# A change to a kernel

A Trainium2 kernel in Tile for eight cores. Each change is traced through the code before it is run; then its result is given, and at the end why.

## The inputs

From the reference program:

~~~python
D_MODEL = 1024
BATCH = 1
SEQ = 512
DEPTH = 1
PLE_DIM = 256
EPS = 1e-6
SSD_HEADDIM = 64
SSD_INNER = D_MODEL
SSD_HEADS = SSD_INNER // SSD_HEADDIM
SSD_GROUPS = 2
SSD_STATE = 128
SSD_CONV = 4
SSD_CHUNK = 128
SSD_CONV_CH = SSD_INNER + 2 * SSD_GROUPS * SSD_STATE
CONF_CH = D_MODEL
CONF_KERNEL = 31
OFF_XBC = SSD_INNER
OFF_DT = OFF_XBC + SSD_CONV_CH
OFF_GLU = OFF_DT + SSD_HEADS
OFF_GATE = OFF_GLU + 2 * CONF_CH
N_IN = OFF_GATE + 2 * D_MODEL
N_GROUPS = 4
EXPERTS_PER_GROUP = 8
N_EXPERTS = N_GROUPS * EXPERTS_PER_GROUP
TOP_K = 2
D_EXPERT = 512
MOE_BLOCK = 256
kernel_name = 'hybrid_ssd_conformer_hmoe_block'
~~~

The reference program's inputs, by name, type and shape, before any split over the cores:

~~~text
x: bfloat16 [1, 512, 1024]
p: bfloat16 [1, 1, 512, 256]
norm_mix_g: bfloat16 [1, 1024]
w_in: bfloat16 [1, 1024, 6672]
ssd_conv_w: bfloat16 [1, 4, 1536]
ssd_conv_b: bfloat16 [1, 1536]
ssd_dt_bias: bfloat16 [1, 16]
ssd_a_log: bfloat16 [1, 16]
ssd_d: bfloat16 [1, 16]
ssd_norm_g: bfloat16 [1, 1024]
w_ssd_out: bfloat16 [1, 1024, 1024]
conf_dw_w: bfloat16 [1, 31, 1024]
conf_dw_b: bfloat16 [1, 1024]
conf_ln_g: bfloat16 [1, 1024]
conf_ln_b: bfloat16 [1, 1024]
w_conf_out: bfloat16 [1, 1024, 1024]
w_o: bfloat16 [1, 1024, 1024]
norm_ffn_g: bfloat16 [1, 1024]
router_group_w: bfloat16 [1, 1024, 4]
router_group_b: bfloat16 [1, 4]
router_expert_w: bfloat16 [1, 1024, 32]
router_expert_b: bfloat16 [1, 32]
expert_w_gate: bfloat16 [1, 32, 1024, 512]
expert_w_up: bfloat16 [1, 32, 1024, 512]
expert_w_down: bfloat16 [1, 32, 512, 1024]
norm_ple_g: bfloat16 [1, 1024]
w_ple_gate: bfloat16 [1, 1024, 1024]
w_ple_proj: bfloat16 [1, 256, 1024]
final_norm_g: bfloat16 [1024]
~~~

## The kernel

This version passes the check below. Parts that the changes do not touch are left out, as marked.

~~~python
from contextlib import ExitStack
import numpy as np
import concourse.bass as bass
from concourse import mybir
from concourse.libnrt import ArmIdentity
from concourse.replica_groups import get_dma_mask_from_physical
BF = mybir.dt.bfloat16
F16 = mybir.dt.float16
F32 = mybir.dt.float32
I32 = mybir.dt.int32
U32 = mybir.dt.uint32
AF = mybir.ActivationFunctionType
OP = mybir.AluOpType
AX = mybir.AxisListType
SH = ("core_a", "core_b", "hbm")
EPS = 1e-6
CAP = 96
SX = 2.0 ** -6
SC = 2.0 ** -4
SY = 2.0 ** -8
NE = 4
PIECES = [(0, 2), (2, 2), (4, 2), (6, 1), (7, 1)]
ORDER = [0, 3, 1, 2]
ARMS = 512
NTH = -(-512 // CAP) - 1
NPE, NDV, NPO = 24, 6, 1
def input_shard_spec():
    return {
        "p": (None, None, SH, None),
        "expert_w_gate": (None, SH, None, None),
        "expert_w_up": (None, SH, None, None),
        "expert_w_down": (None, SH, None, None),
    }
def kernel(tc, ins, outs):
    nc = tc.nc
    V, A, P, T, S = nc.vector, nc.scalar, nc.gpsimd, nc.tensor, nc.sync
    GR = [list(range(8))]
    with ExitStack() as es:
# ... lines 39 to 41 left out
        SZ = {BF: 2, F16: 2, F32: 4, I32: 4, U32: 4}
        def al(name, shape, dt, at=None):
            n = SZ[dt]
            for s in shape[1:]:
                n *= s
            n = (n + 31) // 32 * 32
            if at is None:
                off = cur[0]
                cur[0] += n
            else:
                off = at[0]
                at[0] += n
            return sb.tile(shape, dt, name=name, offset=off)
        def acc(name="acc"):
            return ps.tile([128, 512], F32, name=name, tag="acc", bufs=4)
        def tpt(dt, name="tp"):
            return ps.tile([128, 1024], dt, name=name, tag="tp", bufs=2)
        def smt(name="sm"):
            return ps.tile([128, 512], F32, name=name, tag="sm", bufs=2)
# ... lines 61 to 67 left out
        U = [al(f"U{i}", [128, 4, 512], F16) for i in range(2)]
        UG = al("UG", [128, 4, 32], F16)
# ... lines 70 to 75 left out
        fsrc = [al(f"fsrc{i}", [64, 256], BF) for i in range(4)]
        idb = al("idb", [128, 128], BF)
        idh = al("idh", [128, 128], F16)
        id32 = al("id32", [128, 128], F32)
# ... lines 80 to 90 left out
        vrow = al("vrow", [8, 128], BF)
        vrow2 = al("vrow2", [48, 128], BF)
        vecs = al("vecs", [128, 56], F32)
        crow = al("crow", [32, 128], BF)
        crow2 = al("crow2", [25, 128], BF)
        cvec = al("cvec", [128, 32], F32)
        svec = al("svec", [128, 25], F32)
        gexp = al("gexp", [128, 6, 8, 64], BF)
# ... lines 99 to 120 left out
        NW = ["ga", "gb", "xs", "z"]
# ... lines 122 to 141 left out
        E = al("E", [128, 4, 2, 128], F16)
# ... lines 143 to 169 left out
        ytmp = al("ytmp", [128, 512], F32)
        cvh = al("cvh", [128, 31], F32)
        rbp = al("rbp", [128, 516], F32)
        rbc = rbp[:, 4:516]
# ... lines 174 to 181 left out
        ) as cc:
# ... lines 183 to 189 left out
            def sel(out, src, pat, op, base, cm):
                P.affine_select(out=out[:], in_=src[:], pattern=pat, compare_op=op, fill=0.0, base=base, channel_multiplier=cm)
            sel(idb, onb, [[1, 128]], OP.is_equal, 0, -1)
            sel(id32, on32, [[1, 128]], OP.is_equal, 0, -1)
            sel(tri32, on32, [[1, 128]], OP.is_ge, 0, -1)
# ... lines 195 to 207 left out
            D = S.dma_start
# ... lines 209 to 213 left out
            col = {
                "z": pid * 128, "xs": pid * 128 + 1024,
                "ga": pid * 128 + 2576, "gb": pid * 128 + 3600,
            }
            bulk = []
            def chain(d, depth):
                if len(bulk) >= depth:
                    tc.add_manual_dep(d.ins, bulk[-depth].ins.name, mybir.DependencyInfo(mybir.DependencyClass.Sync, mybir.DependencyReason.DATA), reason="throttle")
                bulk.append(d)
            depth = [4]
            def ld(out, in_):
                chain(S.dma_start(out=out, in_=in_), depth[0])
            def lw(n):
                chain(D(out=win[n][:], in_=w[:, :, bass.ds(col[n], 128)]), 6)
            pidp = P.partition_id()
            Q = P.dma_start
            Q(out=crow[0:31, :], in_=ins["conf_dw_w"][0][:, bass.ds(pidp * 128, 128)])
            Q(out=crow[31:32, :], in_=ins["conf_dw_b"][0:1, bass.ds(pidp * 128, 128)])
            Q(out=dtb[:], in_=ins["ssd_dt_bias"][0:1, bass.ds(pidp * 2, 2)].to_broadcast([128, 2]))
            Q(out=alog[:], in_=ins["ssd_a_log"][0:1, bass.ds(pidp * 2, 2)].to_broadcast([128, 2]))
            Q(out=crow2[0:4, :], in_=ins["ssd_conv_w"][0][:, bass.ds(pidp * 128, 128)])
            Q(out=crow2[20:21, :], in_=ins["ssd_conv_b"][0:1, bass.ds(pidp * 128, 128)])
            Q(out=crow2[21:25, :], in_=ins["ssd_conv_b"][0, 1024:1536].rearrange("(b c) -> b c", c=128))
            lw("xs")
            D(out=wdt[:], in_=w[:, :, bass.ds(pid * 2 + 2560, 2)])
            lw("gb")
            for b in range(4):
                D(out=crow2[4 + b * 4:8 + b * 4, :], in_=ins["ssd_conv_w"][0][:, 1024 + b * 128:1152 + b * 128])
            lw("ga")
            for hh in range(2):
                chain(D(out=wbc[:, hh * 4:hh * 4 + 4, :], in_=w[:, hh * 4:hh * 4 + 4, 2048:2560]), 6)
            lw("z")
            for h in range(2):
# ... lines 247 to 250 left out
            def kv(ap):
                return ap.rearrange("(k p) n -> p k n", p=128)
            for wt, n in [(wco, "w_conf_out"), (wso, "w_ssd_out"), (woo, "w_o")]:
                for hh in range(8):
                    ld(wt[:, hh:hh + 1, :], kv(ins[n][0])[:, hh:hh + 1, :])
            ld(wrb[:, :, 0:4], kv(ins["router_group_w"][0]))
            ld(wrb[:, :, 8:40], kv(ins["router_expert_w"][0]))
            def lexp(e, tl):
                for tt, n, kk in zip(tl, ["expert_w_gate", "expert_w_up", "expert_w_down"], [8, 8, 4]):
                    src = kv(ins[n][0, e])
                    for hh in range(4):
                        sl = slice(hh * kk // 4, (hh + 1) * kk // 4)
                        ld(tt[:, sl, :], src[:, sl, :])
            lexp(0, wexp[0])
            def after(b, a):
                tc.add_manual_dep(b.ins, a.ins.name, mybir.DependencyInfo(mybir.DependencyClass.Sync, mybir.DependencyReason.DATA), reason="order")
            def pw_half(out, in_):
                return P.tensor_tensor(out, in_, half[0:in_.shape[0], 0:in_.shape[1]], OP.pow)
            wsrc_ = [wsrc[:]]
            wu_ = acc("wu")
            def warm(n, dep=None):
                for i in range(n):
                    wi = T.matmul(wu_[:], lhsT=idb[:], rhs=wsrc_[0], start=True, stop=True)
                    if dep is not None:
                        after(wi, dep)
                        dep = None
            warm(4)
            pv = acc("pv")
            pvb = pv[:].bitcast(BF)
            T.transpose(pvb[:, 0:8], vrow[:], idb[0:8, 0:8])
            A.copy(vecs[:, 0:8], pvb[:, 0:8])
            def stat(t):
                if t % 2 == 0:
                    return A.activation(jnk[:], xt[t], AF.Square, scale=1.0 / 32.0, accum_out=ss[:, t:t + 1])
                return V.scalar_tensor_tensor(jnk2[:], xt[t], 1.0 / 1024.0, xt[t], OP.mult, OP.mult, accum_out=ss[:, t:t + 1])
            xp = [ps.tile([128, 1024], BF, name="xp", tag=("tp", "sm")[i // 2], bufs=2) for i in range(4)]
            for t in range(4):
                if t < 2:
                    stat(t)
                for k in range(8):
                    T.transpose(xp[k // 2][:, (k % 2) * 512 + t * 128:(k % 2) * 512 + (t + 1) * 128], xt[t][:, k * 128:(k + 1) * 128], idb[:])
            for k in range(8):
                src = xp[k // 2][:, (k % 2) * 512:(k % 2) * 512 + 512]
                if k % 2:
                    uv = V.tensor_scalar(uT[k], src, vecs[:, k:k + 1], None, OP.mult)
                else:
                    ua = A.activation(uT[k], src, AF.Copy, scale=vecs[:, k:k + 1])
            st2 = stat(2)
            after(st2, ua)
            after(stat(3), uv)
            P.tensor_scalar(ss[:], ss[:], EPS, None, OP.add)
            pwx = pw_half(rst[:], ss[:])
            def pd(out, in_):
                after(P.dma_start(out=out, in_=in_), pwx)
            for i, n in enumerate(["ssd_norm_g", "conf_ln_g", "conf_ln_b"]):
                pd(out=vrow2[i * 8:(i + 1) * 8, :], in_=ins[n][0].rearrange("(c p) -> c p", p=128))
            for i, n in enumerate(["norm_ffn_g", "norm_ple_g"]):
                pd(out=vrow2[24 + i * 8:32 + i * 8, :], in_=ins[n][0].rearrange("(c p) -> c p", p=128))
            pd(out=vrow2[40:48, :], in_=ins["final_norm_g"].rearrange("(c p) -> c p", p=128))
            small = [
                (rbias[:, 0:4], ins["router_group_b"][0:1, :].to_broadcast([64, 4])),
                (rbias[:, 8:40], ins["router_expert_b"][0:1, :].to_broadcast([64, 32])),
            ]
            for o_, i_ in small:
                pd(out=o_, in_=i_)
            V.tensor_copy(rsh[:], rst[:])
            V.tensor_tensor(rsl[:], rst[:], rsh[:], OP.subtract)
            V.memset(onm[:], 1.0 / 1024.0)
            P.tensor_copy(idh[:], id32[:])
            P.tensor_scalar(trs[:], tri32[:], SC, None, OP.mult)
            P.tensor_copy(iotac[:], iotaci[:])
            P.tensor_copy(iota32[:], iota32i[:])
            pc = smt()
            pcb = pc[:].bitcast(BF)
            T.transpose(pcb[:, 0:32], crow[:], idb[0:32, 0:32])
            A.copy(cvec[:], pcb[:, 0:32])
            A.activation(cvh[:], cvec[:, 0:31], AF.Copy, scale=0.5)
            eai = A.activation(ea[:], alog[:], AF.Exp)
            after(eai, st2)
            lastm = [None]
            def proj(names, dep=None):
                o = {n: acc() for n in names}
                for k in range(8):
                    for n in names:
                        mi = T.matmul(o[n][:], lhsT=win[n][:, k, :], rhs=uT[k], start=(k == 0), stop=(k == 7))
                        lastm[0] = mi
                        if dep is not None:
                            after(mi, dep)
                            dep = None
                return o
            dgc0 = []
            for k in range(NPE):
                if k % 5 > 2:
                    di = P.tensor_scalar(dgc[:, k, :], idb[:], cvh[:, k:k + 1], None, OP.mult)
                else:
                    di = A.activation(dgc[:, k, :], idb[:], AF.Copy, scale=cvh[:, k:k + 1])
                dgc0.append(di)
            o1 = proj(["xs"])
            dps = smt()
            for t in range(4):
                for k in range(8):
                    T.matmul(dps[:, t * 2:t * 2 + 2], lhsT=uT[k][:, t * 128:(t + 1) * 128], rhs=wdt[:, k, :], start=(k == 0), stop=(k == 7))
            o2 = proj(["gb"], lastm[0])
            rb = acc("rb")
            for t in range(4):
                for part in (rsh, rsl):
                    T.matmul(rb[:, t * 128:(t + 1) * 128], lhsT=part[:, t:t + 1].to_broadcast([128, 128]), rhs=idb[:], start=(part is rsh), stop=(part is rsl))
            rbi = A.copy(rbc, rb[:])
            V.tensor_tensor(xpad[:, 3:515], o1["xs"][:], rbc, OP.mult)
            V.tensor_tensor(dtp[:], dps[:, 0:8].rearrange("p (c h) -> p c h", h=2), rst[:].unsqueeze(2).to_broadcast([128, 4, 2]), OP.mult)
            V.tensor_tensor(dtp[:], dtp[:], dtb[:].unsqueeze(1).to_broadcast([128, 4, 2]), OP.add)
            A.activation(dtv[:], dtp[:], AF.Softplus)
            V.scalar_tensor_tensor(dta[:], dtv[:], -1.0, ea[:].unsqueeze(1).to_broadcast([128, 4, 2]), OP.mult, OP.mult)
            V.tensor_scalar(dtsc[:], dtv[:], SX, None, OP.mult)
            V.tensor_scalar(dskf[:], dsk[:], SX * SC, None, OP.mult)
            dfl = dta[:].rearrange("p c h -> p (c h)")
            V.tensor_copy(dth[:], dfl)
            V.tensor_tensor(dtl[:], dfl, dth[:], OP.subtract)
            sp = smt()
            T.matmul(sp[:, 0:8], lhsT=trib[:], rhs=dth[:], start=True, stop=False)
            T.matmul(sp[:, 0:8], lhsT=trib[:], rhs=dtl[:], start=False, stop=True)
            V.tensor_copy(acol[:], sp[:, 0:8])
            for cp in range(2):
                sg = ps.tile([128, 512], F32, name="acs", tag="tp", bufs=2)
                for j in range(4):
                    for part in (dth, dtl):
                        T.matmul(sg[:, j * 128:(j + 1) * 128], lhsT=part[:, cp * 4 + j:cp * 4 + j + 1].to_broadcast([128, 128]), rhs=trib[:], start=(part is dth), stop=(part is dtl))
                for j in range(4):
                    sgi = V.tensor_scalar(sgm[:, cp * 4 + j, :], sg[:, j * 128:(j + 1) * 128], acol[:, cp * 4 + j:cp * 4 + j + 1], 0.0, OP.subtract, OP.min)
                sv = sg[:].rearrange("p (c h l) -> p c h l", c=2, h=2)
                A.activation(cdec[:, cp * 2:cp * 2 + 2].unsqueeze(3), sv[:, :, :, 127:128], AF.Exp)
                if cp == 0:
                    A.activation(Ea[:, 0], sv[:, 1], AF.Exp)
                else:
                    A.activation(Ea[:, 1:3], sv, AF.Exp)
                last_exp = A.activation(E[:, cp * 2:cp * 2 + 2, :, :], sgm[:, cp * 4:cp * 4 + 4].rearrange("p (c h) l -> p c h l", h=2), AF.Exp)
            for k, di in enumerate(dgc0):
                after(di, last_exp if k % 5 <= 2 else pwx)
            o2.update(proj(["ga"]))
            V.tensor_tensor(raw[:], o2["gb"][:], rbc, OP.mult)
            thi = A.activation(thg[:], raw[:], AF.Tanh, scale=0.5)
            for k in range(8, NPE):
                if k % 5 <= 2:
                    after(dgc0[k], thi)
            V.tensor_tensor(gar[:], o2["ga"][:], rbc, OP.mult)
            V.scalar_tensor_tensor(gpad[:, 30:542], thg[:], 1.0, gar[:], OP.add, OP.mult)
            pc2 = smt()
            pcb2 = pc2[:].bitcast(BF)
            T.transpose(pcb2[:, 0:25], crow2[:], idb[0:25, 0:25])
            V.tensor_copy(svec[:], pcb2[:, 0:25])
            for k in range(4):
                V.tensor_scalar(dgs[:, k, :], idb[:], svec[:, k:k + 1], None, OP.mult)
            bcp = acc("bcp")
            bcpv = bcp[:, 0:268].rearrange("p (b t) -> p b t", b=4)
            for b in range(4):
                for k in range(8):
                    T.matmul(bcpv[:, b], lhsT=wbc[:, k, b * 128:(b + 1) * 128], rhs=uTp[k][:, bass.ds(pidT * 64 + 1, 67)], start=(k == 0), stop=(k == 7))
            def tap(eng, dst, k, first):
                if first:
                    eng.tensor_scalar(dst[:], gpad[:, k:k + 512], cvh[:, k:k + 1], None, OP.mult)
                else:
                    eng.scalar_tensor_tensor(dst[:], gpad[:, k:k + 512], cvh[:, k:k + 1], dst[:], OP.mult, OP.add)
            for k in range(NPE + NDV, 31):
                tap(P, cvp, k, k == NPE + NDV)
            after(V.tensor_tensor(bcr[:, :, 0:67], bcpv, rbp[:, bass.ds(pidv * 64 + 1, 67)].unsqueeze(1).to_broadcast([128, 4, 67]), OP.mult), sgi)
            for b in range(4):
                V.tensor_scalar(bcv[:, b], bcr[:, b, 0:64], svec[:, 4 + b * 4:5 + b * 4], None, OP.mult)
                for k in range(1, 4):
                    V.scalar_tensor_tensor(bcv[:, b], bcr[:, b, k:k + 64], svec[:, 4 + b * 4 + k:5 + b * 4 + k], bcv[:, b], OP.mult, OP.add)
            cv = acc("cv")
            for k in range(4):
                T.matmul(cv[:], lhsT=dgs[:, k, :], rhs=xpad[:, k:k + 512], start=(k == 0), stop=(k == 3))
            for b in range(4):
                sil = A.activation(sendB[:, b % 2 * 4:b % 2 * 4 + 4, b // 2, :], bcv[:, b].unsqueeze(1).to_broadcast([128, 4, 64]), AF.Silu, bias=svec[:, 21 + b:22 + b])
                after(sil, last_exp)
            inc = cc.remote_dma_broadcast_einops(recvB[:], sendB[:], remote_sem=sB, rearrange="R p S k f -> S p k R f")
            cc.wait_inc(sB, inc, acquire=[recvB[:]])
            after(A.activation(xsT[:], cv[:], AF.Silu, bias=svec[:, 20:21]), last_exp)
            o4 = proj(["z"])
            A.copy(raw[:], o4["z"][:])
            P.tensor_tensor(raw[:], raw[:], rbc, OP.mult)
            after(A.activation(sz[:], raw[:], AF.Silu), last_exp)
            cvc = acc("cvc")
            def conv(lo, hi):
                for k in range(lo, hi):
                    T.matmul(cvc[:], lhsT=dgc[:, k, :], rhs=gpad[:, k:k + 512], start=(k == 0), stop=(k == NPE - 1))
            def gate(i):
                og = proj([("g1", "g2")[i]])
                r = (raw, thg)[i]
                A.copy(r[:], og[("g1", "g2")[i]][:])
                P.tensor_tensor(r[:], r[:], rbc, OP.mult)
                gti = A.activation(sendG[:, :, i, :], r[:].rearrange("p (s t) -> p s t", s=8), AF.Tanh, scale=0.5)
                return gti
            pv2_ = tpt(BF)
            T.transpose(pv2_[:, 0:48], vrow2[:], idb[0:48, 0:48])
            A.copy(vecs[:, 8:56], pv2_[:, 0:48])
            for i, r in enumerate([1, 4, 5, 6, 2, 3]):
                P.tensor_copy(gexp[:, i], vecs[:, r * 8:r * 8 + 8].unsqueeze(2).to_broadcast([128, 8, 64]))
            tpx = tpt(BF)
            for k in range(8):
                T.transpose(tpx[:, k * 64:(k + 1) * 64], xown[:, k * 128:(k + 1) * 128], idb[0:64, 0:64])
            A.copy(xTo[:].rearrange("p c t -> p (c t)"), tpx[:, 0:512])
            tpp = tpt(BF)
            for k in range(2):
                T.transpose(tpp[:, k * 64:(k + 1) * 64], pown[:, k * 128:(k + 1) * 128], idb[0:64, 0:64])
            A.copy(pT[:].rearrange("p c t -> p (c t)"), tpp[:, 0:128])
            conv(0, NPE // 2)
            BT, CT = [recvB[:, i].rearrange("p r f -> p (r f)") for i in range(2)]
            tx = tpt(F16)
            for c in range(4):
                T.transpose(tx[:, c * 128:(c + 1) * 128], xsT[:, c * 128:(c + 1) * 128], idh[:])
            V.tensor_tensor(
                xdt[:].rearrange("p c h q -> p (c h) q"), tx[:, 0:512].rearrange("p (j q) -> p j q", q=64),
                dtsc[:].rearrange("p c h -> p (c h)").unsqueeze(2).to_broadcast([128, 8, 64]), OP.mult)
            V.tensor_tensor(
                xde[:].rearrange("p c h q -> p (c h) q"), xdt[:].rearrange("p c h q -> p (c h) q"),
                E[:, :, :, 127:128].rearrange("p c h o -> p (c h) o").to_broadcast([128, 8, 64]), OP.mult)
            conv(NPE // 2, NPE)
            for k in range(NPE, NPE + NDV):
                tap(V, cvd, k, k == NPE)
            V.tensor_tensor(cvd[:], cvd[:], cvp[:], OP.add)
            V.scalar_tensor_tensor(sendC[:].rearrange("p s t -> p (s t)"), cvc[:], cvec[:, 31:32], cvd[:], OP.add, OP.add)
            inc = cc.remote_dma_broadcast_einops(recvC[:], sendC[:], remote_sem=sC, rearrange="R p S f -> S p R f")
            cc.wait_inc(sC, inc, acquire=[recvC[:]])
            tb = tpt(F16)
            for c in range(3):
                T.transpose(tb[:, c * 128:(c + 1) * 128], BT[:, c * 128:(c + 1) * 128], idh[:])
            A.copy(Bt[:, 0:3, :], tb[:, 0:384].rearrange("p (c n) -> p c n", c=3))
            cb = acc("cb")
            for c in range(4):
                T.matmul(cb[:, c * 128:(c + 1) * 128], lhsT=BT[:, c * 128:(c + 1) * 128], rhs=CT[:, c * 128:(c + 1) * 128], start=True, stop=True)
            V.tensor_tensor(cbm[:], cb[:].rearrange("p (c l) -> p c l", c=4), trs[:].unsqueeze(1).to_broadcast([128, 4, 128]), OP.mult)
            for h in range(2):
                V.tensor_tensor(Mm[:, :, h, :], E[:, :, h, :], cbm[:], OP.mult)
                V.scalar_tensor_tensor(Ct[:, :, h, :], Ea[:, :, h, :], SC, CT[:, 128:512].rearrange("p (c l) -> p c l", c=3), OP.mult, OP.mult)
            gate(0)
            st = smt()
            for c in range(3):
                T.matmul(st[:, c * 128:(c + 1) * 128], lhsT=Bt[:, c, :], rhs=xde[:, c].rearrange("p h q -> p (h q)"), start=True, stop=True)
            V.tensor_copy(stf[:, 0, :], st[:, 0:128])
            for c in range(1, 3):
                for h in range(2):
                    hs = slice(h * 64, h * 64 + 64)
                    V.scalar_tensor_tensor(stf[:, c, hs], stf[:, c - 1, hs], cdec[:, c, h:h + 1], st[:, c * 128 + h * 64:c * 128 + h * 64 + 64], OP.mult, OP.add)
            V.tensor_copy(prevs[:], stf[:])
            yy = [ry[0]]
            F = lambda n, dt=F32, shape=None: al(n, shape or [128, 8, 64], dt, at=yy)
            xc = F("xc"); xg = F("xg"); xc2 = F("xc2", BF); tln = F("tln"); cact = F("cact", F16)
            ysq = F("ysq", BF); yg = F("yg", F16)
            gs1 = F("gs1"); m1 = F("m1"); m2 = F("m2"); mix = F("mix", F16)
            assert yy[0] - ry[0] <= 20480 + 512
            yy = [ry[0]]
            hg = F("hg"); hg16 = F("hg16", F16); hsq = F("hsq", BF)
            yy = [ry[0]]
            xe = F("xe", F16, [128, 8, 3, 128]); Sel = F("Sel", F16, [128, 4, 3, 128]); SelT = F("SelT", F16, [128, 3, 512])
            hgt = F("hgt", F16, [128, 4, CAP]); hdn = F("hdn", BF, [128, 4, CAP])
            hgt2 = F("hgt2", F16, [128, 4, CAP]); hdn2 = F("hdn2", BF, [128, 4, CAP])
            yex = F("yex", F16, [128, 3, 1024])
            e1_at = yy[0]
            yy = [ry[0]]
            h2 = F("h2"); h2g = F("h2g", BF); h2s = F("h2s", BF); pv2 = F("pv2", F32, [64, 1]); pr2 = F("pr2", F32, [64, 1]); pd = F("pd", F32, [64, 64]); pbs = F("pbs", F32, [128, 64])
            lg2 = F("lg2"); tg2 = F("tg2"); h3 = F("h3"); h3g = F("h3g", BF); h3s = F("h3s", BF)
            rt3 = F("rt3", F32, [64, 1]); rr3 = F("rr3", F32, [64, 1])
            assert yy[0] <= e1_at
            yy = [e1_at]
            for e in ORDER[1:3]:
                wexp.update({e: (F(f"wg{e}", BF, [128, 8, 512]), F(f"wu{e}", BF, [128, 8, 512]), F(f"wd{e}", BF, [128, 4, 1024]))})
                lexp(e, wexp[e])
                if e == ORDER[1]:
                    late = len(bulk) - 7
            hT = F("hT")
# ... lines 522 to 546 left out
            def rstd_col(sq, eps, v, r, name, dep=None):
                t = smt(name)
                for k in range(8):
                    ri = T.matmul(t[0:64, 0:1], lhsT=sq[:, k, :], rhs=onm[:, 0:1], start=(k == 0), stop=(k == 7))
                    if dep is not None:
                        after(ri, dep)
                        dep = None
                lnl[:] = [ri]
# ... lines 555 to 559 left out
            def bc_row(r, name, inst=False):
                b = smt(name + "b")
                bi = T.matmul(b[:, 0:64], lhsT=r[:, 0:1].to_broadcast([64, 128]), rhs=id32[0:64, 0:64], start=True, stop=True)
                return (b[:, 0:64], bi) if inst else b[:, 0:64]
            def rstd_row(sq, eps, v, r, name, dep=None):
                rstd_col(sq, eps, v, r, name, dep)
                return bc_row(r, name)
            def bc(ap, n):
                return ap.unsqueeze(1).to_broadcast([128, n, 64])
            lg = gate(1)
            mn = smt("mn")
            for k in range(8):
                mni = T.matmul(mn[:, 0:64], lhsT=onm[:], rhs=recvC[:, k, :], start=(k == 0), stop=(k == 7))
# ... lines 573 to 575 left out
            xgi = V.tensor_tensor(xg[:], xc[:], gexp[:, 4], OP.mult)
            after(lg, xci)
            yp = acc("yp")
            for c in range(4):
                for h in range(2):
                    o = yp[h * 64:(h + 1) * 64, c * 128:(c + 1) * 128]
                    ypi = T.matmul(o, lhsT=xdt[:, c, h, :], rhs=Mm[:, c, h, :], start=True, stop=(c == 0))
                    if c == h == 0:
                        after(ypi, mni)
                    if c:
                        ypi = T.matmul(o, lhsT=prevs[:, c - 1, h * 64:(h + 1) * 64], rhs=Ct[:, c - 1, h, :], start=False, stop=True)
# ... lines 587 to 589 left out
            cc.wait_inc(sY, inc, acquire=[recvY[:]])
            after(xgi, syi)
            rstd_col(xc2, 0, lnv, lnr, "ln")
            after(lg, lnl[1])
            wu_ = acc("wu")
            wsrc_[0] = gpad[:, 30:542]
# ... lines 596 to 604 left out
            V.tensor_tensor(yg[:], recvY[:], gexp[:, 0], OP.mult)
            after(A.activation(ysq[:], recvY[:], AF.Square), cai)
            mmi = []
            def mm64s(wt, rhs, name):
                ts = [acc(name) for hf in range(2)]
                for kh in range(2):
                    for hf in range(2):
                        for d in range(4):
                            for k in range(kh * 4, kh * 4 + 4):
                                T.matmul(ts[hf][:, d * 64:(d + 1) * 64], lhsT=wt[:, k, (hf * 4 + d) * 128:(hf * 4 + d + 1) * 128], rhs=rhs[:, k, :], start=(k == 0 and d == 0), stop=(k == 7 and d == 3))
                return [t[:, 0:256].rearrange("p (c t) -> p c t", c=4) for t in ts]
            def mm64(wt, rhs, name, nk=8, mid=None):
                o = []
                for hf in range(2):
                    t = acc(name)
                    for d in range(4):
                        for k in range(nk):
                            mmi[:] = [T.matmul(t[:, d * 64:(d + 1) * 64], lhsT=wt[:, k, (hf * 4 + d) * 128:(hf * 4 + d + 1) * 128], rhs=rhs[:, k, :], start=(k == 0), stop=(k == nk - 1))]
                            if hf == 1 and d == 1 and k == 0 and mid is not None:
                                after(mmi[0], lnl[0])
                    if hf == 0 and mid is not None:
                        mid()
                    o.append(t[:, 0:256].rearrange("p (c t) -> p c t", c=4))
                return o
            def gate_(i):
                return recvG[:, i * 4:i * 4 + 4].rearrange("p r g f -> p (r g) f")
            yc = mm64(wco, cact, "yc", mid=lambda: after(P.tensor_copy(wr[:], wrb[:]), rstd_col(ysq, 1, yv, yr, "yss", mmi[0])))
            lmm = [mmi[0]]
            after(A.activation(emask[96:128, 0, 3:4], half[96:128, 0:1], AF.Exp, scale=0.0), lnl[1])
            yb, ybi = bc_row(yr, "yss", True)
            after(ybi, lmm[0])
            ys = mm64(wso, yg, "ys")
            for i, q in enumerate(H2):
                V.scalar_tensor_tensor(m2[:, q], gate_(1)[:, q], 1.0, yc[i], OP.add, OP.mult)
            V.scalar_tensor_tensor(gs1[:], gate_(0), 1.0, bc(yb, 8), OP.add, OP.mult)
            for i, q in enumerate(H2):
                m1i = V.tensor_tensor(m1[:, q], ys[i], gs1[:, q], OP.mult)
                if i:
                    after(m1i, mxi)
                mxi = V.tensor_tensor(mix[:, q], m1[:, q], m2[:, q], OP.add)
            ho = mm64s(woo, mix, "ho")
            for i, q in enumerate(H2):
                V.scalar_tensor_tensor(hT[:, q], ho[i], 0.5, xTo[:, q], OP.mult, OP.add)
                V.tensor_tensor(hg[:, q], hT[:, q], gexp[:, 1, q], OP.mult)
                A.activation(hsq[:, q], hT[:, q], AF.Square)
                A.copy(hg16[:, q], hg[:, q])
            rxx = [rx[0]]
            wexp[ORDER[3]] = (al("wgx", [128, 8, 512], BF, at=rxx), al("wux", [128, 8, 512], BF, at=rxx), al("wdx", [128, 4, 1024], BF, at=rxx))
            wpl = al("wpl", [128, 8, 1024], BF, at=rxx)
            wpp = al("wpp", [128, 2, 1024], BF, at=rxx)
            rstd_col(hsq, 0, rt, rr, "tl")
            P.tensor_copy(rbf[:], rbias[:])
            tl2 = smt("tl2")
            for k in range(8):
                T.matmul(tl2[0:64, 0:40], lhsT=hg[:, k, :], rhs=wr[:, k, :], start=(k == 0), stop=(k == 7))
# ... lines 660 to 663 left out
            for i in range(2):
                A.activation(usrc[i][:], tu[0:64, i * 512:(i + 1) * 512], AF.Copy, scale=rr[:, 0:1])
            def send_u(i, sem):
                inc = cc.remote_dma_broadcast_einops(U[i][:], usrc[i][:], remote_sem=sem, repeat="R (a p) f -> S (R p) a f", sizes={"p": 16})
                cc.wait_inc(sem, inc, acquire=[U[i][:]])
# ... lines 669 to 682 left out
            for i in range(2):
                A.activation(gden[:, i:i + 1], vd[:], AF.Tanh, scale=0.5 - i)
            V.tensor_scalar(gden[:, 2:4], gden[:, 0:2], gp[:, 1:2], gp[:, 1:2], OP.mult, OP.add)
            V.tensor_scalar(gA[:], iota32[:], eif[:, 0:1], gden[:, 2:3], OP.is_equal, OP.mult)
# ... lines 687 to 694 left out
            ug4 = UG[:, :, bass.ds(pidv * 4, 4)]
            mski = V.tensor_scalar(msk[:], ug4, 0.0, None, OP.is_gt)
            V.tensor_copy(G4h[:], ug4)
            pp = smt("pp")
            for a in range(4):
                T.matmul(pp[:, a * 4:a * 4 + 4], lhsT=trib[:], rhs=msk[:, a, :], start=True, stop=(a == 0))
                for b in range(a):
                    T.matmul(pp[:, a * 4:a * 4 + 4], lhsT=onb[:], rhs=msk[:, b, :], start=False, stop=(b == a - 1))
            for b in range(4):
                T.matmul(pp[:, 16:20], lhsT=onb[:], rhs=msk[:, b, :], start=(b == 0), stop=(b == 3))
            V.tensor_tensor(posh[:].rearrange("p a e -> p (a e)"), pp[:, 0:16], msk[:].rearrange("p a e -> p (a e)"), OP.mult)
            depth[0] = 5
            lexp(ORDER[3], wexp[ORDER[3]])
            for d in bulk[late:late + 5]:
                after(d, gst)
            after(P.memset(ovf[:], 0.0), mski)
            def moe_round(SelT, yex):
                for a in range(4):
                    sl_ = V.tensor_tensor(Sel[:, a, :, 0:CAP], iotac[:].unsqueeze(1).to_broadcast([128, 3, CAP]), posh[:, a, 0:3].unsqueeze(2).to_broadcast([128, 3, CAP]), OP.is_equal)
                    sl_ = V.tensor_tensor(Sel[:, a, :, CAP:128], iotac[:].rearrange("p (j c) -> p j c", j=3), posh[:, a, 3:4].unsqueeze(2).to_broadcast([128, 3, 32]), OP.is_equal)
                sels.append(sl_)
                for dh in range(2):
                    os_ = [acc("xe") if dh == 0 or d > 1 else ps.tile([128, 512], F32, name="xe", tag="tp", bufs=2) for d in range(4)]
                    for a in range(4):
                        for d in range(4):
                            T.matmul(os_[d][:, 0:384], lhsT=U[dh][:, a, d * 128:(d + 1) * 128], rhs=Sel[:, a].rearrange("p e c -> p (e c)"), start=(a == 0), stop=(a == 3))
                    for d in range(4):
                        f = xe[:, dh * 4 + d].rearrange("p e c -> p (e c)")
                        if d % 2:
                            V.tensor_copy(f, os_[d][:, 0:384])
                        else:
                            A.copy(f, os_[d][:, 0:384])
                wps = smt("wps")
                for j in range(3):
                    for a in range(4):
                        T.matmul(wps[:, j * 4:j * 4 + 4], lhsT=Sel[:, a, j, :], rhs=G4h[:, a, :], start=(a == 0), stop=(a == 3))
                V.tensor_tensor(wcm[:], wps[:, 0:12].rearrange("p (j e) -> p j e", j=3), emask[:], OP.mult)
                V.reduce_sum(wc[:], wcm[:], axis=AX.X)
                for j in range(3):
                    tS = tpt(F16, "tS")
                    for a in range(4):
                        T.transpose(tS[:, a * 128:(a + 1) * 128], Sel[:, a, j, :], idh[:])
                    V.tensor_scalar(SelT[:, j].rearrange("c (r a u) -> c a r u", r=8, a=4), tS[:, 0:512].rearrange("c (a r u) -> c a r u", a=4, r=8), wc[:, j:j + 1], None, OP.mult)
                def gate_up(e):
                    wg, wu, wd = wexp[e]
                    def xs_(k):
                        return xe[:, k, e, 0:CAP] if e < 3 else xe[:, k, :, CAP:128]
                    og, ou = acc("og"), acc("ou")
                    for f in range(4):
                        for k in range(8):
                            T.matmul(og[:, f * CAP:(f + 1) * CAP], lhsT=wg[:, k, f * 128:(f + 1) * 128], rhs=xs_(k), start=(k == 0), stop=(k == 7))
                    for f in range(4):
                        for k in range(8):
                            T.matmul(ou[:, f * CAP:(f + 1) * CAP], lhsT=wu[:, k, f * 128:(f + 1) * 128], rhs=xs_(k), start=(k == 0), stop=(k == 7))
                    sg_, hd_ = (hgt, hdn) if ORDER.index(e) % 2 == 0 else (hgt2, hdn2)
                    A.activation(sg_[:].rearrange("p f c -> p (f c)"), og[:, 0:4 * CAP], AF.Silu)
                    V.tensor_tensor(hd_[:].rearrange("p f c -> p (f c)"), ou[:, 0:4 * CAP], sg_[:].rearrange("p f c -> p (f c)"), OP.mult)
                def down(e):
                    wd = wexp[e][2]
                    hd_ = hdn if ORDER.index(e) % 2 == 0 else hdn2
                    for hh in range(2):
                        oy = acc("oy")
                        for f in range(4):
                            T.matmul(oy[0:CAP, :], lhsT=hd_[:, f, :], rhs=wd[:, f, hh * 512:(hh + 1) * 512], start=(f == 0), stop=(f == 3))
                        hs = slice(hh * 512, (hh + 1) * 512)
                        for j in range(3):
                            if e < 3 and j != e:
                                continue
                            o_, i_ = (yex[0:CAP, j, hs], oy[0:CAP, :]) if e < 3 else (yex[CAP:128, j, hs], oy[j * 32:(j + 1) * 32, :])
                            if (hh + j * (e == 3)) % 2:
                                V.tensor_copy(o_, i_)
                            else:
                                A.copy(o_, i_)
                gate_up(ORDER[0])
                for i in range(1, NE):
                    gate_up(ORDER[i])
                    down(ORDER[i - 1])
                down(ORDER[NE - 1])
            def combine(SelT, yex, d):
                o = acc("cmb")
                for j in range(3):
                    T.matmul(o[:], lhsT=yex[:, j, d * 128:(d + 1) * 128], rhs=SelT[:, j, :], start=(j == 0), stop=(j == 2))
                return o
            sels = []
            moe_round(SelT, yex)
            after(V.reduce_max(cntf[:, 0:1], pp[:, 16:20], axis=AX.X), sels[0])
            V.tensor_tensor(cntf[:, 1:1 + NTH], thr[:], cntf[:, 0:1].to_broadcast([128, NTH]), OP.is_lt)
            V.reduce_sum(cntf[:, 0:1], cntf[:, 1:1 + NTH], axis=AX.X)
            V.tensor_copy(cnti[:, 0:1], cntf[:, 0:1])
            nr = nc.values_load(cnti[0:1, 0:1], min_val=0, max_val=NTH)
            with tc.If(nr > 0):
                with tc.For_i(0, nr, 1) as i:
                    V.tensor_scalar(posh[:], posh[:], -float(CAP), None, OP.add)
                    moe_round(SelT2, yex2)
                    for d in range(8):
                        o = combine(SelT2, yex2, d)
                        V.tensor_tensor(ovf[:, d], o[:], ovf[:, d], OP.add)
            ld(wpp[:], kv(ins["w_ple_proj"][0]))
            for hh in range(8):
                ld(wpl[:, hh:hh + 1, :], kv(ins["w_ple_gate"][0])[:, hh:hh + 1, :])
            for d in range(8):
                o = combine(SelT, yex, d)
                p, (d0, n) = [(i, pc) for i, pc in enumerate(PIECES) if pc[0] <= d < sum(pc)][0]
                V.tensor_tensor(msend[p][:, :, d - d0, :], o[:].rearrange("q (r f) -> q r f", r=8), ovf[:, d].rearrange("q (r f) -> q r f", r=8), OP.add)
                if d == d0 + n - 1:
                    inc = cc.remote_dma_broadcast_einops(recvM[p][:], msend[p][:], remote_sem=sM[p], rearrange="R p S c f -> S p R c f")
                    cc.wait_inc(sM[p], inc, acquire=[recvM[p][:]])
            pps = acc("pps")
            for d in range(8):
                for k in range(2):
                    T.matmul(pps[:, d * 64:(d + 1) * 64], lhsT=wpp[:, k, d * 128:(d + 1) * 128], rhs=pT[:, k, :], start=(k == 0), stop=(k == 1))
            A.activation(pw[:], pps[:], AF.Copy, scale=0.5)
            wu_ = acc("wu")
            wsrc_[0] = wpl[:, 0, 0:512]
            warm(4)
        fat = [re0]
        fin = [al(f"fin{i}", [128, 4, 256], BF, at=fat) for i in range(4)]
        frr = al("frr", [128, 4, 1], F32, at=fat)
        ids = [ArmIdentity(k, n=ARMS) for k in range(ARMS)]
        with tc.collective(replica_groups=GR, shared_outs=[f[:] for f in fin] + [frr[:]], sems=5) as cc:
            mo = []
            for hf in range(2):
                mt = acc("mo")
                mo.append(mt[:, 0:256].rearrange("p (c t) -> p c t", c=4))
                for p, (d0, n) in enumerate(PIECES):
                    if d0 // 4 != hf:
                        continue
                    for r in range(8):
                        lmo = T.matmul(mt[:, d0 % 4 * 64:(d0 % 4 + n) * 64], lhsT=idh[:], rhs=recvM[p][:, r].rearrange("p c f -> p (c f)"), start=(r == 0), stop=(r == 7))
            for q in H2:
                V.tensor_tensor(h2[:, q], mo[q.start // 4], hT[:, q], OP.add)
                V.tensor_tensor(h2g[:, q], h2[:, q], gexp[:, 2, q], OP.mult)
                A.activation(h2s[:, q], h2[:, q], AF.Square)
            rstd_col(h2s, 0, pv2, pr2, "sp2", lmo)
            pga = [acc("pg") for hf in range(2)]
            for kh in range(2):
                for hf in range(2):
                    for d in range(4):
                        for k in range(kh * 4, kh * 4 + 4):
                            pgi = T.matmul(pga[hf][:, d * 64:(d + 1) * 64], lhsT=wpl[:, k, (hf * 4 + d) * 128:(hf * 4 + d + 1) * 128], rhs=h2g[:, k, :], start=(k == 0 and d == 0), stop=(k == 7 and d == 3))
                            after(pgi, lmo)
                    if kh == 1 and hf == 0:
                        pb, pbi = bc_row(pr2, "sp2", True)
                        after(pbi, pgi)
                        lmo = pbi
            warm(9, pbi)
# ... lines 841 to 843 left out
            for i, q in enumerate(H2):
                V.tensor_tensor(lg2[:, q], pg[i], bc(pbs[:], 4), OP.mult)
                A.activation(tg2[:, q], lg2[:, q], AF.Tanh, scale=0.5)
                V.scalar_tensor_tensor(tg2[:, q], tg2[:, q], 1.0, pwv[:, q], OP.add, OP.mult)
                V.tensor_tensor(h3[:, q], tg2[:, q], h2[:, q], OP.add)
                A.activation(h3s[:, q], h3[:, q], AF.Square)
                V.tensor_tensor(h3g[:, q], h3[:, q], gexp[:, 3, q], OP.mult)
            def gather(dst, src, sem):
                inc = cc.remote_dma_broadcast_einops(dst[:], src[:], remote_sem=sem, repeat="R (p a) f -> S (R p) a f", sizes={"p": 16})
                cc.wait_inc(sem, inc, acquire=[dst[:]])
            tf = [tpt(BF, "tf") for i in range(2)]
            for i in range(4):
                ft = tf[i // 2][0:64, i % 2 * 256:(i % 2 + 1) * 256]
                for k in range(2):
                    T.transpose(ft[:, k * 128:(k + 1) * 128], h3g[:, i * 2 + k, :], idb[:])
                if i % 2:
                    A.copy(fsrc[i][:], ft)
                else:
                    V.tensor_copy(fsrc[i][:], ft)
# ... lines 863 to 866 left out
            for i in range(4):
                for a in range(4):
                    if a == 3:
                        A.activation(fin[i][:, a, :], fin[i][:, a, :], AF.Copy, scale=frr[:, a, :])
                    else:
                        V.tensor_scalar(fin[i][:, a, :], fin[i][:, a, :], frr[:, a, :], None, OP.mult)
                S.dma_start(out=outs[0][0].rearrange("(q a) f -> q a f", a=4)[:, :, i * 256:(i + 1) * 256], in_=fin[i][:])
~~~

## The check

Each version is built for the chip and then run in the instruction-level simulator with its race detector on. The run must end, and the outputs must be finite and agree with the reference within bounds. A version can fail by a data race, a semaphore race, a deadlock, NaN or inf, wrong values, a read of memory that it has not written, or a refusal by the build. The simulator fills memory that was never written with NaN and refuses most reads of bytes that still belong to an earlier tile. Tile gives a tile its slot at its first write; tiles of one tag take their slots in the order in which the code first writes them, while other ready work may be reordered; a deadlock over slots is found when the kernel is built.

## Change 1, to the kernel above

~~~diff
--- before.py
+++ after.py
@@ -320,11 +320,6 @@
             P.tensor_scalar(trs[:], tri32[:], SC, None, OP.mult)
             P.tensor_copy(iotac[:], iotaci[:])
             P.tensor_copy(iota32[:], iota32i[:])
-            pc = smt()
-            pcb = pc[:].bitcast(BF)
-            T.transpose(pcb[:, 0:32], crow[:], idb[0:32, 0:32])
-            A.copy(cvec[:], pcb[:, 0:32])
-            A.activation(cvh[:], cvec[:, 0:31], AF.Copy, scale=0.5)
             eai = A.activation(ea[:], alog[:], AF.Exp)
             after(eai, st2)
             lastm = [None]
@@ -351,6 +346,12 @@
                 for k in range(8):
                     T.matmul(dps[:, t * 2:t * 2 + 2], lhsT=uT[k][:, t * 128:(t + 1) * 128], rhs=wdt[:, k, :], start=(k == 0), stop=(k == 7))
             o2 = proj(["gb"], lastm[0])
+            pc = smt()
+            pcb = pc[:].bitcast(BF)
+            cti = T.transpose(pcb[:, 0:32], crow[:], idb[0:32, 0:32])
+            after(cti, lastm[0])
+            A.copy(cvec[:], pcb[:, 0:32])
+            A.activation(cvh[:], cvec[:, 0:31], AF.Copy, scale=0.5)
             rb = acc("rb")
             for t in range(4):
                 for part in (rsh, rsl):
@@ -427,6 +428,7 @@
             cc.wait_inc(sB, inc, acquire=[recvB[:]])
             after(A.activation(xsT[:], cv[:], AF.Silu, bias=svec[:, 20:21]), last_exp)
             o4 = proj(["z"])
+            zlast = lastm[0]
             A.copy(raw[:], o4["z"][:])
             P.tensor_tensor(raw[:], raw[:], rbc, OP.mult)
             after(A.activation(sz[:], raw[:], AF.Silu), last_exp)
@@ -442,7 +444,8 @@
                 gti = A.activation(sendG[:, :, i, :], r[:].rearrange("p (s t) -> p s t", s=8), AF.Tanh, scale=0.5)
                 return gti
             pv2_ = tpt(BF)
-            T.transpose(pv2_[:, 0:48], vrow2[:], idb[0:48, 0:48])
+            pvi = T.transpose(pv2_[:, 0:48], vrow2[:], idb[0:48, 0:48])
+            after(pvi, zlast)
             A.copy(vecs[:, 8:56], pv2_[:, 0:48])
             for i, r in enumerate([1, 4, 5, 6, 2, 3]):
                 P.tensor_copy(gexp[:, i], vecs[:, r * 8:r * 8 + 8].unsqueeze(2).to_broadcast([128, 8, 64]))
@@ -761,7 +764,10 @@
                             if e < 3 and j != e:
                                 continue
                             o_, i_ = (yex[0:CAP, j, hs], oy[0:CAP, :]) if e < 3 else (yex[CAP:128, j, hs], oy[j * 32:(j + 1) * 32, :])
-                            if (hh + j * (e == 3)) % 2:
+                            if hh and e == ORDER[NE - 1]:
+                                V.tensor_copy(o_[:, 0:256], i_[:, 0:256])
+                                A.copy(o_[:, 256:512], i_[:, 256:512])
+                            elif (hh + j * (e == 3)) % 2:
                                 V.tensor_copy(o_, i_)
                             else:
                                 A.copy(o_, i_)
~~~

### Trace

1. The hunks.
   - Hunk 1 removes the `pc` block (`smt()`, transpose of `crow`, writes of `cvec` and `cvh`) from before `eai`.
   - Hunk 2 puts that block after `o2 = proj(["gb"], lastm[0])`, with `after(cti, lastm[0])`; tag "sm".
   - Hunk 3 saves `zlast`, the last matmul of the "z" projection.
   - Hunk 4 adds `after(pvi, zlast)` to the transpose of `vrow2`; tag "tp".
   - Hunk 5 splits the last expert's `hh == 1` copy of `oy` into columns 0:256 on VectorE and 256:512 on ScalarE.

2. Moved writes: who reads `cvec` and `cvh`, and where? `cvec` is read by the `cvh` activation, and much later as `cvec[:, 31:32]` for `sendC`. `cvh` is read by `tap`, after the new place, and by the `dgc0` loop. That loop stands after `lastm = [None]` and `proj`'s definition, and before `o1 = proj(["xs"])`. It is not touched by the diff. The new order of the text is: `dgc0` loop, `o1`, `dps`, `o2`, then `pc` and `cvh`.

3. The loop by hand, NPE = 24. k=0: 0 % 5 = 0, so `A.activation(dgc[:, 0, :], idb[:], AF.Copy, scale=cvh[:, 0:1])`. k=3: `P.tensor_scalar(dgc[:, 3, :], idb[:], cvh[:, 3:4], ...)`. k=13: 13 % 5 = 3, GpSimd, `cvh[:, 13:14]`. k=23: 23 % 5 = 3, GpSimd, `cvh[:, 23:24]`. All 24 read a column of `cvh` with no earlier write of it in the printed code. Its only printed write is `A.activation(cvh[:], cvec[:, 0:31], AF.Copy, scale=0.5)`, now traced later.

4. Could the later manual edges bring the reads behind that write? The edges are `after(di, last_exp if k % 5 <= 2 else pwx)` and, for k ≥ 8 on ScalarE, `after(dgc0[k], thi)`. Neither names the `cvh` write. `last_exp` comes from `sgm`, `acol` and `dth`; `thi` from `raw` and `rbc`; `pwx` from `ss`. None depends on `cvh`. Dependencies follow the traced accesses, so a read traced first makes the later write wait for it: the `cvh` activation is held behind all 24 reads. The old read-after-write has become a write-after-read, and even a late `dgc` instruction gets the bytes from before the write.

5. Is anything else in those bytes? `cvh = al("cvh", [128, 31], F32)` takes 124 bytes, rounded to 128, at its own offset from `cur`. Some setup lines are left out; no printed line fills `cvh`, and a weight scale has no reason to be prefilled. The read therefore meets unwritten bytes, NaN in the simulator, and would carry on through `dgc` into `cvc` and `sendC`.

6. Does the reversed order close a cycle that the build would find first? The `cvh` write waits for `dgc` reads, which wait for `last_exp` and `thi`. Those wait for `o2["gb"]`, `rbc`, `sp` and `sg`. The `pc` slot is freed by `A.copy(cvec...)`, which reads no `cvh`; "sm" order is now `dps`, `pc`, `sp`. `sp` needs a free "sm" slot; that of `dps` frees after the first `dtp` multiply. `cti` waits only for gb's last matmul. There is no loop back to the `cvh` write.

7. Hunk 4: can `pv2_` hold up what "z" needs? `zlast` needs an "acc" slot, `win["z"]` and `uT`, and none of these needs `vecs[:, 8:56]` or a "tp" slot. Later `tpx` and `tpp` come after it in the text, so the chain runs forward only.

8. Hunk 5: `ORDER[3]` is 2, so e = 2, j = 2, hh = 1. `yex[0:96, 2, 512:1024]` is cut into two halves of 256, and so is `oy[0:96, :]`. Shapes agree, and both engines may read PSUM. The Trainium skill's PSUM page says ScalarE and VectorE reads of one bank and quadrant collide even on disjoint columns; Tile, however, serializes two engines on one bank within a tensor, so the two copies run one after the other. The written halves are disjoint.

9. Weighing: hunks 3 to 5 only add forward edges or serialized copies. The certain fault, on any schedule, is that `dgc` reads `cvh` ahead of its only visible write. It is met at the read itself, before NaN reaches an output, so the forecast is a failure by reading never-written memory; NaN downstream is the second candidate.

Verdict before the run: it reads memory that it has not written, or goes out of bounds (chance of passing: 3 in 100).

### Result

The version read memory that it had not written, or went out of bounds.

~~~text
concourse.bass_interp.WorkerFailure: Worker process crashed during simulation: 1 (exit code 1), 2 (exit code 1), 3 (exit code 1), 4 (exit code 1), 5 (exit code 1), 6 (exit code 1), 7 (exit code 1), 8 (exit code 1)
Worker 1 raised RuntimeError: Attempt to read data for sbuf tensor cvh_223 (id: 129) accessed memory that's uninitialized
(The other workers' errors are in this exception's `raised`, and on stderr.)
~~~

## Trying a fix

Step 3 found it: worker 1's `cvh_223` (id 129) is `cvh`, read by the untouched `dgc0` loop before hunk 2's moved write. The repair must trace that write before all 24 reads; moving the loop below it keeps the transpose late.

~~~diff
--- before.py
+++ after.py
@@ -334,11 +334,4 @@
                             dep = None
                 return o
-            dgc0 = []
-            for k in range(NPE):
-                if k % 5 > 2:
-                    di = P.tensor_scalar(dgc[:, k, :], idb[:], cvh[:, k:k + 1], None, OP.mult)
-                else:
-                    di = A.activation(dgc[:, k, :], idb[:], AF.Copy, scale=cvh[:, k:k + 1])
-                dgc0.append(di)
             o1 = proj(["xs"])
             dps = smt()
@@ -353,4 +346,11 @@
             A.copy(cvec[:], pcb[:, 0:32])
             A.activation(cvh[:], cvec[:, 0:31], AF.Copy, scale=0.5)
+            dgc0 = []
+            for k in range(NPE):
+                if k % 5 > 2:
+                    di = P.tensor_scalar(dgc[:, k, :], idb[:], cvh[:, k:k + 1], None, OP.mult)
+                else:
+                    di = A.activation(dgc[:, k, :], idb[:], AF.Copy, scale=cvh[:, k:k + 1])
+                dgc0.append(di)
             rb = acc("rb")
             for t in range(4):
~~~

Every `dgc` instruction now follows the `cvh` write in the trace and waits for it. `dgc0` is still filled before the loops that add edges. The move crosses only projection and `dps` matmuls and the `pc` block, so no slot order changes again. The `cvh` write needs only `crow` and gb's last matmul, which need no `dgc`, so no cycle appears. A fault hidden in hunks 4 or 5 is the remaining, small risk. Chance of passing: 91 in 100.

The patched version passed the check.

The pass confirms that the 24 reads of `cvh` now follow its write; the patched version was not run on a chip. This cures the fault and keeps every hunk. No `dgc` instruction can now start during the "gb" projection, because hunk 2's `after(cti, lastm[0])` puts the `cvh` write behind gb's last matmul. "The `cvh` write needs only `crow` and gb's last matmul" is false: it also needs `idb` and an "sm" slot. Hunks 4 and 5 passed only together with the rest.

## Why change 1 failed

The rule comes from Tile's tracing: a dependency follows the order in which accesses are written, so a read traced first makes the later write wait for it. Before the change the `pc` block stood above the loop, and each `dgc` instruction waited for the `cvh` write.

A chip would be harmed too: the diagonals in `dgc` would be built from whatever SBUF held, and flow into `cvc` and `sendC`.

The trace in hindsight. The forecast was right. Steps 2 and 3 decided it, setting the untouched loop against the moved write; step 4 showed that no manual edge leads back to that write. These three hold.

Step 5 rested partly on left-out setup lines and on a guess that nothing prefills `cvh`; the message settles that. Step 6's doubt about a build deadlock is settled as well, since the simulation started. Step 8's serialized copies are left alone by the repair, and the patched version passed with them.

One clause of step 6 is too narrow: `cti` does not wait only for gb's last matmul, since it also needs `crow`, `idb` and an "sm" slot that earlier `xp` tiles held. None of these depends on `cvh`, so the step's conclusion stands. Step 7 is too broad where it says that `uT` needs no "tp" slot: `uT[0]` to `uT[3]` are written from the `xp` tiles of that tag. Those tiles come before `pv2_` in the text, so its conclusion stands too.

To carry over. When a block that fills a buffer is moved down in Tile code, list every read of that buffer between the old and the new place: manual edges that delay those reads do not make them wait for a write traced after them.
